# Two-layer transformer trunk: gated feed-forward, retention, latent attention, convolution, adaptive norms

A Trainium2 kernel in Tile, and a series of changes to it. Each change is traced through the code, then its result is given.

The kernel records every matmul, vector, activation and DMA step as an `Op` with tracked reads and writes, then `order()` list-schedules the ops per engine and `emit()` issues them. Weights arrive in units, one per `slot`, are split into high and low parts and multiplied in three matmuls. The matmuls recorded while `prog.main` is set form a chain on PE. PSUM is eight named banks: a `bank()` call without a name rotates through `mmring`, and the attention stages `att0`, `att1`, `att2` are staggered over later slots with `sched`. Beyond that chain, dependencies come mainly from overlapping regions, and in the attention stages `region` tracks a whole bank as one region for every bank except D.

## The inputs

The reference program's inputs, by name, type and shape:

~~~text
x_prompt: float32 [1, 128, 1024]
x_sample: float32 [1, 128, 1024]
cache_mla_ckv: float32 [1, 2, 128, 256]
cache_mla_krope: float32 [1, 2, 128, 32]
state_ret_fwd: float32 [1, 2, 4, 128, 256]
state_ret_bwd: float32 [1, 2, 4, 128, 256]
c: float32 [1, 1024]
c_ctx: float32 [1024]
ada_w: float32 [2, 1024, 9216]
ada_b: float32 [2, 9216]
ffn1_w_in: float32 [2, 1024, 5632]
ffn1_w_out: float32 [2, 2816, 1024]
ffn2_w_in: float32 [2, 1024, 5632]
ffn2_w_out: float32 [2, 2816, 1024]
post_ln_g: float32 [2, 3, 1024]
post_ln_b: float32 [2, 3, 1024]
mix_w_in: float32 [2, 1024, 7968]
conv_w_dw: float32 [2, 31, 512]
conv_b_dw: float32 [2, 512]
conv_ln_g: float32 [2, 512]
conv_ln_b: float32 [2, 512]
conv_w_out: float32 [2, 512, 1024]
ret_decay_fwd: float32 [2, 4]
ret_decay_bwd: float32 [2, 4]
ret_w_out: float32 [2, 1024, 1024]
mla_q_norm: float32 [2, 512]
mla_w_uq: float32 [2, 512, 768]
mla_kv_norm: float32 [2, 256]
mla_w_ukv: float32 [2, 256, 1024]
mla_w_out: float32 [2, 512, 1024]
mix_w_o: float32 [2, 1024, 1024]
~~~

## The kernel

This version passes the check below. Parts that the changes do not touch are left out, as marked.

~~~python
from contextlib import ExitStack
import numpy as np
import concourse.bass as bass
import concourse.tile as tile
from concourse import mybir
F32 = mybir.dt.float32
F32R = mybir.dt.float32r
I32 = mybir.dt.int32
BF16 = mybir.dt.bfloat16
AF = mybir.ActivationFunctionType
ALU = mybir.AluOpType
PSUM = bass.MemoryType.PSUM
P = 128
L = 2
D = 1024
KT = 8
FF = 2816
FT = FF // P
T = 256
TOK = 128
HEADS = 4
ALPHA = (2 * L) ** 0.25
LN_EPS = 1e-5
RMS_EPS = 1e-6
MH = 8
ROPE = 32
SCALE = (64 + 32) ** -0.5
TAPS = 31
HALO = TAPS // 2
PADW = TOK + 2 * HALO
MIX = dict(glu_a=0, glu_g=512, r_q=1024, r_k=1536, r_v=2048, r_g=3072, m_q=4096, m_kv=4608, m_kr=4864, br=4896)
UNIT = 1024
def _swap(d):
    return d ^ 8
def _r(c0, n=P):
    return list(range(c0, c0 + n))
# ... lines 37 to 73 left out
    def br(i, f):
        return ("br", i, f), [(w, k8, _r(MIX["br"] + i * D + f * P))]
    def ret(f):
        return ("ret", f), [("ret_w_out", k8, _r(f * P))]
    def mla(p):
        return ("mla", p), [("mla_w_out", k4, _r((2 * p + i) * P)) for i in range(2)]
# ... lines 80 to 110 left out
def _units():
    out = []
    for l in range(L):
        for seq in (_ffn_units(1), _mix_units(), _ffn_units(2)):
            for key, parts in seq:
                out.append((l, key, parts, sum(len(ks) * len(cols) for _, ks, cols in parts)))
    return out
# ... lines 118 to 132 left out
COLS = {}
def _col_layout():
    at = 0
    for name, n in (("adab", L * 72), ("lng", L * 24), ("lnb", L * 24), ("qn", L * 4), ("kvn", L * 2),
                    ("cg", L * 4), ("cb", L * 4), ("cbias", L * 4), ("cw", L * 4 * TAPS), ("cc", 16), ("dec", L * 8)):
        COLS[name] = (at, n)
        at += n
    return at
NCOL = _col_layout()
def _pack_cols(inp):
    def cols(a):
        return a.reshape(-1, P).T
# ... lines 145 to 153 left out
CONST = {}
def _const_layout():
    at = 0
    for name, n in (("ident", P), ("perm", P), ("cs", 2 * T), ("ctab", TOK), ("stab", TOK), ("dp", TOK), ("dm", TOK),
                    ("ip", TOK), ("im", TOK), ("zf", 1), ("zb", 1)):
        CONST[name] = (at, n)
        at += n
    return at
NCONST = _const_layout()
def _consts():
# ... lines 164 to 183 left out
    parts = {
        "ident": np.eye(P, dtype=f), "perm": perm, "cs": np.concatenate([ev, od], axis=1),
        "ctab": np.tile(cosd, (4, 1)), "stab": np.tile(sind, (4, 1)),
# ... lines 187 to 191 left out
N_RAW = 4
LEADS = dict(lo=160, U=144, sg=8)
T_LEAD = 40
N_HL = 5
N_ADA = 4
ROUNDS = [0, 0, 8, 8, 8, 0, 8, 0, 0, 8, 8, 2, 8, 8, 8, 4, 8, 2]
LEAD = 3
LAST = (3, 5, 7)
HALF = 128
CENTER = ((0, 2), (2, 4), (4, 6), (6, 8))
EARLY = 4
TAIL_F = 7
TAIL_M = 6
D_SLACK = 1000
FIRST = 512
GATE = 2
GATE_C = 14
WORD = 4
PAD = 1000
WAIT = 150
MARGIN = 500
IDLE = 0.4
DEP = {("PE", "PE"): 0, ("DVE", "DVE"): 130, ("ACT", "ACT"): 145, ("ACT", "DVE"): 145, ("DVE", "ACT"): 200}
DEP_ANY = 200
DEP_PE = 350
def _lat(a, b):
    return DEP.get((a, b), DEP_PE if b == "PE" else DEP_ANY)
class Op:
    __slots__ = ("eng", "dur", "fn", "deps", "succ", "late", "due", "chain", "left", "ready", "nbytes", "pad")
    def __init__(self, eng, dur, fn, chain, due, nbytes, pad):
        self.pad = pad
        self.eng, self.dur, self.fn, self.chain, self.due, self.nbytes = eng, dur, fn, chain, due, nbytes
        self.deps, self.succ = set(), []
        self.late, self.left, self.ready = 1e18, 0, 0.0
class Program:
    def __init__(self):
        self.ops, self.writes, self.reads = [], {}, {}
        self.tenants, self.who, self.tiles = {}, {}, {}
        self.banks = set()
        self.main = False
        self.slot = 0
        self.pad = 0
    def region(self, ap):
        if isinstance(ap, str):
            return ap, 0, 1, 0, 1
        name = ap.tensor.name
        if name in self.banks and name not in self.parts:
            return name, 0, P, 0, 512
        if name in self.tenants:
# ... lines 241 to 243 left out
        p0, lo = divmod(ap.offset, row)
        hi = lo + 1 + sum((n - 1) * st for st, n in dims[1:])
        return name, p0, p0 + dims[0][1], lo, hi
    def real(self, ap):
        if not hasattr(ap, "tensor") or ap.tensor.name not in self.tenants:
            return ap
        name = ap.tensor.name
        tag, _, make = self.tenants[name]
        if name not in self.tiles:
            self.tiles[name] = make()
        x = self.tiles[name]
        if x.dtype != ap.dtype:
            x = x.bitcast(ap.dtype)
        return bass.AP(x.tensor, ap.offset, ap.ap)
    def occupy(self, op, i, ap, write):
        if isinstance(ap, str) or ap.tensor.name not in self.tenants:
            return
        name = ap.tensor.name
        tag = self.tenants[name][0]
        cur = self.who.get(tag)
        if cur is None or cur[0] != name:
            assert write and (cur is None or self.tenants[name][1] > self.tenants[cur[0]][1])
            cur = self.who[tag] = (name, cur[2] if cur else [], [])
        cur[2].append(i)
        if write:
            op.deps.update(cur[1])
    def add(self, eng, dur, fn, reads=(), writes=(), nbytes=0):
        i = len(self.ops)
        op = Op(eng, dur, fn, self.main and eng == "PE", self.slot, nbytes, 0 if self.main or eng != "PE" else self.pad)
        self.ops.append(op)
        def hits(table, r):
            return [j for (p0, p1, lo, hi, j) in table.get(r[0], ()) if p0 < r[2] and r[1] < p1 and lo < r[4] and r[3] < hi]
        for ap in writes:
            self.occupy(op, i, ap, True)
        for ap in reads:
            self.occupy(op, i, ap, False)
        for r in map(self.region, reads):
            op.deps.update(hits(self.writes, r))
            self.reads.setdefault(r[0], []).append((*r[1:], i))
        for r in map(self.region, writes):
            op.deps.update(hits(self.writes, r))
            op.deps.update(hits(self.reads, r))
            for table in (self.writes, self.reads):
                table[r[0]] = [x for x in table.get(r[0], ()) if not (r[1] <= x[0] and x[1] <= r[2] and r[3] <= x[2] and x[3] <= r[4])]
            self.writes[r[0]].append((*r[1:], i))
        op.deps.discard(i)
        return op
    def order(self):
        ops = self.ops
        prev, first = None, {}
        for i, op in enumerate(ops):
            if op.chain:
                first.setdefault(op.due, i)
                if prev is not None:
                    op.deps.add(prev)
                prev = i
        slots = sorted(first)
        import bisect
        for i, op in enumerate(ops):
            for d in op.deps:
                ops[d].succ.append(i)
            op.left = len(op.deps)
        end = 1e7
        for i in range(len(ops) - 1, -1, -1):
            op = ops[i]
            late = end
            for j in op.succ:
                late = min(late, ops[j].late - _lat(op.eng, ops[j].eng))
            if not op.chain:
                k = bisect.bisect_right(slots, op.due)
                if k < len(slots) and first[slots[k]] > i:
                    late = min(late, ops[first[slots[k]]].late)
            op.late = late - op.dur
        free, now, later = {}, {}, {}
        for e in ("PE", "DVE", "ACT", "SP", "POOL"):
            free[e], now[e], later[e] = 0.0, [], []
        import heapq
        for i, op in enumerate(ops):
            if not op.left:
                heapq.heappush(later[op.eng], (0.0, i))
        pipe = 0.0
        out = []
        while len(out) < len(ops):
# ... lines 327 to 341 left out
            op = ops[i]
            soon = [(ops[j].late, r) for r, j in later[e] if r < t + op.dur - WAIT and ops[j].late + MARGIN < op.late]
            if soon and not op.nbytes:
                r = min(soon)[1]
                fit = [(ops[j].late, j) for _, j in now[e] if t + ops[j].dur < r + WAIT]
                if fit:
                    heapq.heappush(now[e], (op.late, i))
# ... lines 349 to 351 left out
                    op = ops[i]
                elif r - t < IDLE * op.dur:
                    heapq.heappush(now[e], (op.late, i))
                    free[e] = r
                    continue
            if op.nbytes:
                free[e] = t + 60
                pipe = max(pipe, t + 1300) + op.nbytes / 350.0
                done = pipe + 700
            else:
                free[e] = done = t + op.dur
            out.append((t, i))
            for j in op.succ:
                s = ops[j]
                s.ready = max(s.ready, done + _lat(e, s.eng))
                s.left -= 1
                if not s.left:
                    heapq.heappush(later[s.eng], (s.ready + s.pad, j))
        self.span = max(free.values())
        return [i for _, i in sorted(out)]
    def emit(self):
        for i in self.order():
            self.ops[i].fn()
def _n(ap):
    n = 1
    for _, c in ap.ap[1:]:
        n *= c
    return n
class Recorder:
    def __init__(self, nc, prog):
        self.nc, self.prog, self.gate = nc, prog, []
        self.real = prog.real
    def psum(self, *aps):
        return any(a.tensor.name in self.prog.banks for a in aps if hasattr(a, "tensor"))
    def matmul(self, out, lhsT, rhs, start, stop):
        n = _n(rhs)
        if lhsT.dtype == F32R:
            dur = max(n, 256) / 2.4 + 2.2
        else:
            dur = 2 * max(107, n / 1.2)
        self.prog.add("PE", dur, lambda: self.nc.tensor.matmul(self.real(out), self.real(lhsT), self.real(rhs), start=start, stop=stop), [lhsT, rhs], [out])
    def strips(self, items, start, stop):
        def fn():
            for out, lhsT, rhs in items:
                r = self.nc.tensor.matmul(self.real(out), self.real(lhsT), self.real(rhs), start=start, stop=stop)
            return r
        dur = sum(2 * max(107, _n(rhs) / 1.2) for _, _, rhs in items) / 4 + 70
        self.prog.add("PE", dur, fn, [x for _, a, b in items for x in (a, b)],
                      [o for o, _, _ in items] + ["strips"])
    def transpose(self, out, in_, ident):
        self.prog.add("PE", 214, lambda: self.nc.tensor.transpose(self.real(out), self.real(in_), self.real(ident)), [in_, ident], [out])
    def dve(self, out, ins, fn, fast=False, extra=0, also=()):
        n = max(_n(x) for x in [out] + [a for a in ins if hasattr(a, "tensor")])
        ps = self.psum(out, *ins)
        dur = 68 + n / (1.92 if fast and not ps else 0.96) + extra
        self.prog.add("DVE", dur, fn, [a for a in ins if hasattr(a, "tensor")], [out, *also])
    def tensor_tensor(self, out, in0, in1, op):
        self.dve(out, [in0, in1], lambda: self.nc.vector.tensor_tensor(out=self.real(out), in0=self.real(in0), in1=self.real(in1), op=op))
    def scalar_tensor_tensor(self, out, in0, scalar, in1, op0, op1, accum_out=None):
        kw = {} if accum_out is None else {"accum_out": accum_out}
        self.dve(out, [in0, scalar, in1], lambda: self.nc.vector.scalar_tensor_tensor(
            out=self.real(out), in0=self.real(in0), scalar=self.real(scalar), in1=self.real(in1), op0=op0, op1=op1,
            **kw), False, 60 * hasattr(scalar, "tensor"), list(kw.values()))
    def tensor_scalar(self, out, in0, scalar1, scalar2, op0, op1=None):
        kw = {} if op1 is None else {"op1": op1}
        self.dve(out, [in0, scalar1, scalar2], lambda: self.nc.vector.tensor_scalar(
            out=self.real(out), in0=self.real(in0), scalar1=self.real(scalar1), scalar2=self.real(scalar2), op0=op0, **kw), True, 60 * hasattr(scalar1, "tensor") + 60 * hasattr(scalar2, "tensor"))
    def tensor_copy(self, out, in_):
        self.dve(out, [in_], lambda: self.nc.vector.tensor_copy(self.real(out), self.real(in_)), True)
    def reduce_max(self, out, in_):
        self.dve(out, [in_], lambda: self.nc.vector.reduce_max(self.real(out), self.real(in_), axis=mybir.AxisListType.X))
    def reciprocal(self, out, in_):
        self.dve(out, [in_], lambda: self.nc.vector.reciprocal(self.real(out), self.real(in_)), False, 6 * _n(in_))
    def bn_stats(self, out, in_):
        self.dve(out, [in_], lambda: self.nc.vector.bn_stats(self.real(out), self.real(in_)))
    def bn_aggr(self, out, in_):
        self.dve(out, [in_], lambda: self.nc.vector.bn_aggr(self.real(out), self.real(in_)))
    def memset(self, out, value):
        self.dve(out, [], lambda: self.nc.vector.memset(self.real(out), value), True)
    def activation(self, out, in_, func, bias=None, scale=None, accum_out=None):
        kw = {k: v for k, v in (("bias", bias), ("scale", scale), ("accum_out", accum_out)) if v is not None}
        ptr = [x for x in (bias, scale) if hasattr(x, "tensor")]
        dur = (50 if self.psum(in_) else 95) + max(_n(out), _n(in_)) / 1.2 + 93 * len(ptr) + (60 if accum_out is not None else 0)
        reads, writes = [in_] + ptr, [out] + ([accum_out] if accum_out is not None else [])
        if func in (AF.Tanh, AF.Ln, AF.Silu, AF.Exp):
            reads.append("act_table")
        self.prog.add("ACT", dur, lambda: self.nc.scalar.activation(self.real(out), self.real(in_), func, **{k: self.real(v) for k, v in kw.items()}), reads, writes)
    def table(self, name):
        self.prog.add("ACT", 1300, lambda: self.nc.scalar.preload_act_table_set(name), [], ["act_table"])
    def load(self, out, in_, queue="SP"):
        q = self.nc.sync if queue == "SP" else self.nc.gpsimd
        self.prog.add(queue, 60, lambda: q.dma_start(self.real(out), self.real(in_)), self.gate, [out], P * WORD * _n(out))
    def store(self, out, in_, queue="POOL"):
        q = self.nc.sync if queue == "SP" else self.nc.gpsimd
        self.prog.add(queue, 60, lambda: q.dma_start(self.real(out), self.real(in_)), [in_], [], P * WORD * _n(in_))
FFN_UNITS = 2 * FT + 3 * KT
MIX_UNITS = len(list(_mix_units()))
LAYER = 2 * FFN_UNITS + MIX_UNITS
def _ada_plan():
    f1, m1, f2, l1 = FFN_UNITS, FFN_UNITS + MIX_UNITS, LAYER, LAYER + FFN_UNITS
    parts = [
        ("k", (0, 1), -1, -1),
        ("d", (2, 3, 4, 5, 8), D0, f1 - 4), ("d", (6, 7), f1 + MIXD_A, f1 + MIXD_B), ("k", (2, 3, 4), 6, f1 - 4), ("k", (5,), f1 - 1, f1 - 1),
        ("k", (6, 7), f1 + MIX_A, f1 + MIX_B), ("k", (8,), m1 - 1, m1 - 1),
        ("d", (9, 10, 11, 12, 13, 14, 15, 17), m1 + 6, l1 - 4), ("d", (16,), l1 + MIXD_A, l1 + MIXD_B), ("k", (9, 10), m1 + 6, f2 - 4), ("k", (11,), f2 - 1, f2 - 1),
        ("k", (12, 13), f2 + 6, l1 - 4), ("k", (14, 15), l1 - 1, l1 - 1),
        ("k", (16,), l1 + MIX_A, l1 + MIX_B), ("k", (17,), l1 + MIX_UNITS - 1, l1 + MIX_UNITS - 1)]
    out = []
    for kind, rounds, a, b in parts:
        seq = [(r, x) for r in rounds for x in range(ROUNDS[r] if kind == "d" else KT - ROUNDS[r])]
        out += [(a + (b - a) * (i + 0.5) / len(seq), kind, r, x) for i, (r, x) in enumerate(seq)]
    assert len(out) == L * 9 * KT
    return sorted(out, key=lambda e: e[0])
MIX_A = 2
MIX_B = 60
MIXD_A = 48
MIXD_B = 80
D0 = 7
class Trunk:
    RINGS = dict(raw=(N_RAW, UNIT), hi=(N_HL, UNIT), lo=(N_HL, UNIT), ada=(N_ADA, 1024), T1=(1, 2048), U=(1, 4096),
                 T2=(1, 2048), T3=(1, 2048), T4=(1, 4096), T6=(1, 2048), T7=(1, 1024), CM=(1, 2048), sg=(8, T),
                 tA=(2, T), tB=(2, T), tC=(2, T), w512=(2, 512), aa=(4, 512),
                 s0=(1, 512), acc=(1, 512), adasb=(1, T), A=(2, 16), B=(2, 16), G=(2, 16), ag=(2, 8), **{"as": (4, 16)}, ab=(2, 8),
                 mx=(3, 4), zc=(2, 2), bs=(2, 12), ba=(2, 4), rx=(2, 8), ry=(2, 8), rw=(2, 8),
                 d0=(1, 16), d1=(1, 16), d2=(1, 16), d3=(1, 16), d4=(1, 16))
    SHARED = ("T1", "T2", "T3", "T4", "T6", "T7", "CM")
    BANKS = ("m0", "m1", "m2", "E", "A", "B", "C", "D")
    def __init__(self, ctx, tc, io, scratch):
# ... lines 480 to 484 left out
        self.keep = ctx.enter_context(tc.tile_pool(name="keep", bufs=1))
        ps = ctx.enter_context(tc.tile_pool(name="ps", bufs=1, space=PSUM))
        self.rings, self.shared, self.n_tenants = {}, {}, 0
        self.scratch = scratch
        for tag, (n, w) in self.RINGS.items():
            if tag in self.SHARED:
                continue
            if tag in LEADS:
                self.keep.tile([P, LEADS[tag]], F32, name=f"lead_{tag}")
            x = self.keep.tile([P, n * w], F32, name=f"ring_{tag}")
# ... lines 495 to 498 left out
        self.banks = {b: ps.tile([P, 512], F32, name=f"bank{b}") for b in self.BANKS}
        self.prog.banks = {b.tensor.name for b in self.banks.values()}
        self.prog.parts = {self.banks["D"].tensor.name}
        self.mmring, self.mmi = ("m0", "m1", "m2", "E"), 0
        self.raw, self.hi, self.lo = {}, {}, {}
        self.cur = 0
# ... lines 505 to 518 left out
    def t(self, tag, shape, dt=F32):
        if tag in self.SHARED:
            x = self.tenant(tag, dt)
        else:
            ring = self.rings[tag]
            x = ring[1][ring[0] % len(ring[1])]
            ring[0] += 1
        n = int(np.prod(shape))
        x = x[:, 0:n]
        if len(shape) == 2:
            x = x.rearrange("p (a b) -> p a b", a=shape[0])
        elif len(shape) == 3:
            x = x.rearrange("p (a b c) -> p a b c", a=shape[0], b=shape[1])
        return x if dt == F32 else x.bitcast(dt)
    def tenant(self, tag, dt):
# ... lines 534 to 537 left out
        self.prog.tenants[x.tensor.name] = (tag, self.n_tenants, lambda: self.keep.tile([P, w], dt, tag=tag, name=name))
        return x
    def bank(self, name=None):
        if name is None:
            name = self.mmring[self.mmi % len(self.mmring)]
            self.mmi += 1
        return self.banks[name]
    def cv(self, name, i=0, n=1):
        a, _ = COLS[name]
        return self.cols[:, a + i:a + i + n]
    def kc(self, name):
        a, n = CONST[name]
        return self.const[:, a:a + n]
    def tt(self, out, a, b, op):
        self.nc.tensor_tensor(out=out, in0=a, in1=b, op=op)
    def stt(self, out, a, s, b, op0, op1):
        self.nc.scalar_tensor_tensor(out=out, in0=a, scalar=s, in1=b, op0=op0, op1=op1)
    def ts(self, out, a, s1, s2, op0, op1=None):
        if op1 is None:
            self.nc.tensor_scalar(out=out, in0=a, scalar1=s1, scalar2=None, op0=op0)
        else:
            self.nc.tensor_scalar(out=out, in0=a, scalar1=s1, scalar2=s2, op0=op0, op1=op1)
    def act(self, out, a, f, **kw):
        self.nc.activation(out, a, f, **kw)
    def cuts(self, k, n):
        step = FIRST if k < 4 else n
        return [(a, a + step) for a in range(0, n, step)]
# ... lines 565 to 589 left out
    def mmA(self, ps, i, off, xhi, xlo, start, stop, m=P):
        nc = self.nc
        wh, wl = self.hi[i][:, off:off + m], self.lo[i][:, off:off + m]
        nc.matmul(ps, wh, xhi, start=start, stop=False)
        nc.matmul(ps, wh, xlo, start=False, stop=False)
        nc.matmul(ps, wl, xhi, start=False, stop=stop)
    def mmB(self, ps, i, off, n, xhi, xlo, start, stop):
        nc = self.nc
        wh, wl = self.hi[i][:, off:off + n], self.lo[i][:, off:off + n]
        nc.matmul(ps, xhi, wh, start=start, stop=False)
        nc.matmul(ps, xhi, wl, start=False, stop=False)
        nc.matmul(ps, xlo, wh, start=False, stop=stop)
    def sched(self, delta, fn):
        self.stages.setdefault(self.cur + delta, []).append(fn)
    def slot(self, key, mm, evac=None):
        assert self.units[self.cur][1] == key, (self.units[self.cur][1], key)
        self.prog.slot = self.cur
        self.ensure_split(self.cur + LEAD)
        self.run_bg()
        self.prog.main = True
        mm(self.cur)
        self.prog.main = False
        self.end_slot(evac)
# ... lines 613 to 659 left out
    def ada_take(self):
        self.ada_load()
        buf = self.ada_t.pop(0)
        return buf[0], buf
    def ada_done(self, buf):
        if not (buf[1] and self.ada_closing):
            self.ada_free.append(buf)
            self.ada_load()
    def ada_start(self, q, A):
        nc = self.nc
        ps = self.bank("D")
        for kk in range(4):
            w, buf = self.ada_take()
            for e in range(2):
                k = 2 * kk + e
                nc.strips([(ps[32 * j:32 * j + 32, q * P:(q + 1) * P], self.sil[:, k, :],
                            w[:, (e * 4 + j) * P:(e * 4 + j + 1) * P]) for j in range(4)], k == 0, k == KT - 1)
            self.ada_done(buf)
            self.ada_at += 1
        sb = self.t("adasb", [T])
        self.act(sb[:, 0:P], ps[:, q * P:(q + 1) * P], AF.Copy)
        tp = self.bank("C")[:, 0:P]
        nc.transpose(tp, sb[:, 0:P], self.kc("ident"))
# ... lines 683 to 687 left out
    def ada_piece(self):
        nc = self.nc
        _, kind, r, k = self.plan[self.ada_at]
        self.ada_at += 1
        nd = ROUNDS[r]
        w, buf = self.ada_take()
        bias = self.cv("adab", r * 8, 8)
        dst = self.mod[:, r * 8:(r + 1) * 8, :]
        slot = self.prog.slot
        if kind == "d":
            self.prog.slot = slot + D_SLACK
            if k == 0:
                self.asum[r] = self.t("as", [KT, 2])
            asum, n = self.asum[r], nd * P
            for f in range(UNIT // n):
                wf = w[:, f * n:(f + 1) * n]
                for g in range(2):
                    nc.scalar_tensor_tensor(out=self.junk[:, 0:n] if g == 0 else wf, in0=wf, scalar=1.0,
                                            in1=self.rows[:, g, D - n:], op0=ALU.mult, op1=ALU.mult,
                                            accum_out=asum[:, k * (UNIT // n) + f, g:g + 1])
            if k == nd - 1:
                if r in self.half_done:
                    self.tt(dst, dst, asum, ALU.add)
                else:
                    self.half_done.add(r)
                    out = dst if nd == KT else asum
                    self.tt(out, asum, bias.unsqueeze(2).to_broadcast([P, KT, 2]), ALU.add)
        else:
            if k == 0:
                self.half = 1 - self.half
            ps = self.bank("D")[:, self.half * T:(self.half + 1) * T]
            nc.strips([(ps[32 * j:32 * j + 32], self.sil[:, k, :], w[:, T * j:T * j + T]) for j in range(4)],
                      k == 0, k == KT - nd - 1)
            if k == KT - nd - 1:
                sb = self.t("adasb", [T])
                self.act(sb, ps, AF.Copy)
                tp = self.bank("C")[:, 0:T]
                for b in range(2):
                    nc.transpose(tp[:, b * P:(b + 1) * P], sb[:, b * P:(b + 1) * P], self.kc("ident"))
                src = tp.rearrange("p (b j r) -> p j b r", b=2, j=4)[:, :, :, 0:2]
                if r in self.half_done:
                    add = self.asum[r].rearrange("p (j b) g -> p j b g", j=4)
                else:
                    add = bias.rearrange("p (j b) -> p j b", j=4).unsqueeze(3).to_broadcast([P, 4, 2, 2])
                self.half_done.add(r)
                self.tt(dst.rearrange("p (j b) g -> p j b g", j=4), src, add, ALU.add)
        self.prog.slot = slot
        self.ada_done(buf)
    def mods(self, l, m):
        r = l * 9 + m
        assert all(e[2] != r for e in self.plan[self.ada_at:]), (r, self.cur)
        return self.mod[:, r * 8:(r + 1) * 8, :]
    def mod_cols(self, l, m, prev):
        sh, sc = self.mods(l, m), self.mods(l, m + 1)
        A = self.t("A", [KT, 2])
        g = self.cv("lng", prev * 8, 8).unsqueeze(2).to_broadcast([P, KT, 2])
        b = self.cv("lnb", prev * 8, 8).unsqueeze(2).to_broadcast([P, KT, 2])
        B = self.t("B", [KT, 2])
# ... lines 746 to 749 left out
    def gate_cols(self, l, m, c):
        G = self.t("G", [KT, 2])
        self.ts(G, self.mods(l, m), c, None, ALU.mult)
        return G
    def setup(self):
        nc, io = self.nc, self.io
        self.cols = self.keep.tile([P, NCOL], F32, name="cols")
        self.const = self.keep.tile([P, NCONST], F32, name="const")
        self.mod = self.keep.tile([P, L * 72, 2], F32, name="mod")
        self.sil = self.keep.tile([P, KT, 32], F32, name="sil")
        self.ax = self.keep.tile([P, KT, T], F32, name="ax")
        self.lg = self.keep.tile([P, L * 8], F32, name="lg")
        self.onesD = self.keep.tile([P, P], F32, name="onesD")
        self.ones512 = self.keep.tile([P, P], F32, name="ones512")
        self.junk = self.rings["s0"][2].bitcast(BF16)
        self.hp = self.keep.tile([P, 4, 2, PADW], F32, name="hp")
        self.keep.tile([P, T_LEAD], F32, name="lead_t")
# ... lines 767 to 781 left out
        A = self.t("A", [KT, 2])
# ... lines 783 to 787 left out
        self.next_ax(self.z, None)
    def gated(self, fn):
        self.nc.gate = [self.lo[max(self.lo)]] if self.lo else []
        fn()
        self.nc.gate = []
    def more_ada(self):
        self.ada_limit += 1
        if self.ada_limit == 16 + N_ADA:
            self.ada_limit = 1000
        self.gated(self.ada_load)
# ... lines 798 to 812 left out
        def load():
            self.rows = self.rings[tag][2].rearrange("p (g n) -> p g n", g=2)
            self.nc.load(self.rows, self.io["crow"])
        def silu():
            for g in range(2):
                self.act(self.rows[:, g, :], self.rows[:, g, :], AF.Silu)
# ... lines 819 to 841 left out
    def rsqrt_neg2(self, v, n):
        w = self.t("w512", [512])[:, :n]
        y = self.t("w512", [512])[:, :n]
        self.act(y, v, AF.Ln)
        self.act(y, y, AF.Exp, scale=-0.5)
        return w, y
    def polish(self, v, w, y):
        self.tt(w, y, y, ALU.mult)
        self.tt(w, w, v, ALU.mult)
        self.stt(y, w, 3.0, y, ALU.subtract, ALU.mult)
        return y
# ... lines 853 to 880 left out
    def z_evac(self, f, ps):
        G = self.G
# ... lines 883 to 915 left out
    def ln_acc(self, f):
        acc, z = self.acc, self.z
        sq = self.t("tB", [T])
        self.act(sq, z[:, f, :], AF.Square)
        self.tt(acc[:, 0:T], acc[:, 0:T], z[:, f, :], ALU.add)
        self.tt(acc[:, T:512], acc[:, T:512], sq, ALU.add)
    def ln_finish(self, cols, prev, final=False):
        nc = self.nc
        z = self.z
# ... lines 925 to 944 left out
        def center(a, b):
            self.tt(z[:, a:b, :], z[:, a:b, :], mean.unsqueeze(1).to_broadcast([P, b - a, T]), ALU.subtract)
# ... lines 947 to 952 left out
        def norm(f):
            for a, b in CENTER:
                if a >= EARLY and a == f:
                    center(a, b)
            for c in cuts if f < 1 else [slice(0, T)]:
                self.stt(z[:, f, c], z[:, f, c], -0.5, y[:, c], ALU.mult, ALU.mult)
# ... lines 959 to 972 left out
    def first_four(self, keys, evacs, rest=None):
# ... lines 974 to 985 left out
        for j in range(4):
            self.ensure_split(base + 4 + (j > 0))
            self.end_slot(lambda j=j: evacs[j](pss[j]))
    def proj(self, ps, x, k0=0, ks=KT, off=0, start=True, stop=True):
        def mm(i):
            for k in range(ks):
                self.mmA(ps, i, off + k * P, x[:, k0 + k, 0, :], x[:, k0 + k, 1, :],
                         start and k == 0, stop and k == ks - 1)
        return mm
    def htile(self, f):
        for name, a, n in self.hmap:
            if a <= f < a + n:
                return self.h[name][:, f - a]
    def ffn(self, l, s):
        G = None
# ... lines 1001 to 1003 left out
        def evac_g(f, ps):
            h1 = self.t("tB", [T])
            self.act(h1, ps[:, 0:T], AF.Silu)
            tg[f] = h1
# ... lines 1008 to 1035 left out
                def mm(i):
                    for k in range(n):
                        ht = self.htile(k0 + k)
                        self.mmA(ps[:, 0:T], i, k * P, ht[:, 0, :], ht[:, 1, :], c == 0 and k == 0, c == 2 and k == n - 1)
# ... lines 1040 to 1042 left out
    def mixer(self, l):
# ... lines 1044 to 1109 left out
        def evac_kr(ps):
            krx = self.t("a3", [512])[:, 0:T]
            kx["x"] = krx
            self.act(krx, ps[:, 0:T], AF.Copy)
            nc.store(io["okr"][l], krx[0:ROPE, 0:TOK])
        def rope1():
            krx = kx["x"]
            pp = self.bank("B")
            nc.matmul(pp[:, 0:TOK], self.kc("perm"), krx[:, TOK:T], start=True, stop=True)
            kf = self.t("a2", [512])[:, 0:384]
            self.act(kf[:, 0:TOK], krx[:, 0:TOK], AF.Copy)
            self.act(kf[:, TOK:T], krc, AF.Copy)
            t1 = self.t("tB", [T])
            self.tt(t1[:, 0:TOK], krx[:, TOK:T], self.kc("ctab"), ALU.mult)
# ... lines 1124 to 1127 left out
            kv = kext.rearrange("p (a e) k -> p a e k", e=2)
            self.act(kv[64:128, :, 0, :], kf[64:128].unsqueeze(1).to_broadcast([64, 4, 384]), AF.Copy)
            self.act(kv[0:64, :, 1, :], kf[0:64].unsqueeze(1).to_broadcast([64, 4, 384]), AF.Copy)
        self.sched(2, rope1)
        ps = self.bank()
# ... lines 1133 to 1150 left out
        for f in range(4):
            pa = self.bank()
            self.slot(("ga", f), self.proj(pa[:, 0:T], self.u))
            pg = self.bank()
            self.slot(("gg", f), self.proj(pg[:, 0:T], self.u), lambda: evac_gg(f, pa, pg))
        st = {}
        qx = self.t("T3", [MH, T])
        def mm_uq(ps):
            def mm(i):
                for e in range(2):
                    for k in range(4):
                        self.mmA(ps[:, e * T:(e + 1) * T], i, (e * 4 + k) * P, mq[:, k, 0, :], mq[:, k, 1, :], k == 0, k == 3)
            return mm
        for j in range(4):
            ps = self.bank()
            self.slot(("uq", j), mm_uq(ps), lambda: self.tt(
                qx[:, 2 * j:2 * j + 2, :], ps.rearrange("p (e t) -> p e t", e=2), csr, ALU.mult))
        kp = [self.bank(b) for b in ("m0", "m1", "m2", "E")]
        def mm_ukn(i):
            for p in range(4):
                for k in range(2):
                    self.mmA(kp[p][:, 0:384], i, (p * 2 + k) * P, ckv[:, k, 0, :], ckv[:, k, 1, :], k == 0, k == 1)
        def evac_ukn():
            kext = kx["k"]
            for p in range(4):
                self.act(kext[0:64, 2 * p, :], kp[p][0:64, 0:384], AF.Copy)
                self.nc.tensor_copy(kext[64:128, 2 * p + 1, :], kp[p][64:128, 0:384])
        self.slot(("ukn",), mm_ukn, evac_ukn)
        self.mmring, self.mmi = ("m0", "m1", "m2"), 0
        vm = self.t("T6", [3, 512])
        vp = [self.bank() for _ in range(3)]
        def mm_ukv(i):
            for b in range(3):
                for k in range(2):
                    self.mmB(vp[b], i, k * 512, 512, ckv[:, k, 0, b * P:(b + 1) * P], ckv[:, k, 1, b * P:(b + 1) * P],
                             k == 0, k == 1)
        def evac_ukv():
            for b in range(3):
                self.act(vm[:, b, :], vp[b], AF.Copy)
        self.slot(("ukv",), mm_ukv, evac_ukv)
        catm = self.t("CM", [4, 2, T], F32R)
        def att0(h):
            kext = kx["k"]
            sc = self.bank("AB"[h % 2])
            nc.matmul(sc[:, 0:TOK], qx[:, h, 0:TOK], kext[:, h, 0:TOK], start=True, stop=True)
            nc.matmul(sc[:, TOK:384], qx[:, h, TOK:T], kext[:, h, TOK:384], start=True, stop=True)
            mx = self.t("mx", [4])
            for g, (a, b) in enumerate(((0, TOK), (TOK, 384))):
                nc.reduce_max(mx[:, g:g + 1], sc[:, a:b])
            self.ts(mx[:, 0:2], mx[:, 0:2], -SCALE, None, ALU.mult)
            pr = self.t(f"a{h % 2}", [512])
            for g, (a, b) in enumerate(((0, TOK), (TOK, 384))):
                nc.activation(pr[:, a:b], sc[:, a:b], AF.Exp, bias=mx[:, g:g + 1], scale=SCALE,
                                     accum_out=mx[:, 2 + g:3 + g])
            nc.reciprocal(mx[:, 2:4], mx[:, 2:4])
            self.act(pr[:, 0:TOK], pr[:, 0:TOK], AF.Copy, scale=mx[:, 2:3])
            self.ts(pr[:, TOK:384], pr[:, TOK:384], mx[:, 3:4], None, ALU.mult)
            st["p", h] = pr
        def att1(h):
            pr = st.pop(("p", h))
            tp = self.bank("C")
            for b in range(3):
                nc.transpose(tp[:, b * P:(b + 1) * P], pr[:, b * P:(b + 1) * P], ident)
            pt = self.t(f"a{2 + h % 2}", [512])
            self.act(pt[:, 0:384], tp[:, 0:384], AF.Copy)
            st["t", h] = pt
        def att2(h):
            pt = st.pop(("t", h))
            o = (h % 2) * 64
            if h % 2 == 0:
                st["o"] = self.bank("E")
            po = st["o"][o:o + 64]
            v = lambda b: vm[:, b, h * 64:(h + 1) * 64]
            nc.matmul(po[:, 0:TOK], v(0), pt[:, 0:TOK], start=True, stop=True)
            nc.matmul(po[:, TOK:T], v(1), pt[:, TOK:2 * TOK], start=True, stop=False)
            nc.matmul(po[:, TOK:T], v(2), pt[:, 2 * TOK:3 * TOK], start=False, stop=True)
            if h % 2:
                ps = st["o"][:, 0:T]
                c = catm[:, h // 2, 0, :]
                self.act(c, ps, AF.Copy)
                self.tt(catm[:, h // 2, 1, :], ps, c.bitcast(F32), ALU.subtract)
        for h in range(MH):
            self.sched(h + 4, lambda h=h: att2(h))
        for h in range(MH):
            self.sched(h + 2, lambda h=h: att1(h))
        for h in range(MH):
            self.sched(h, lambda h=h: att0(h))
        qk = self.t("T1", [HEADS, 2, T])
        vr = self.t("T2", [2, D])
        def load_s0(h):
            s0 = self.t("s0", [512]).rearrange("p (d n) -> p d n", d=2)
            nc.load(s0, io["s0"][l, h], "POOL")
            st["s0"] = s0
        def ret0(h):
            gf = self.lg[:, l * 8 + h:l * 8 + h + 1]
            gb = self.lg[:, l * 8 + 4 + h:l * 8 + 5 + h]
# ... lines 1247 to 1256 left out
            for g in range(2):
                c = slice(g * TOK, (g + 1) * TOK)
                nc.matmul(ps[:, c], qk[:, h, 1, c], qk[:, h, 0, c], start=True, stop=True)
            nc.transpose(ps[:, T:384], qk[:, h, 1, 0:TOK], ident)
            sm = self.t("a1", [512])
            self.tt(sm[:, 0:T].rearrange("p (g t) -> p g t", g=2), ps[:, 0:T].rearrange("p (g t) -> p g t", g=2),
                    mk[:, 0:TOK].unsqueeze(1).to_broadcast([P, 2, TOK]), ALU.mult)
            self.act(sm[:, T:384], ps[:, T:384], AF.Copy, scale=zc[:, 0:1])
            self.act(sm[:, 384:512], ps[:, T:384], AF.Copy, scale=zc[:, 1:2])
            qs = self.t("a2", [512])
            self.tt(qs[:, 0:T].rearrange("p (g t) -> p g t", g=2),
                    qk[:, h, 0, TOK:T].unsqueeze(1).to_broadcast([P, 2, TOK]),
                    mk[:, TOK:384].rearrange("p (g t) -> p g t", g=2), ALU.mult)
            st["sm"], st["qs"] = sm, qs
        def ret1(h):
            sm, qs, s0 = st.pop("sm"), st.pop("qs"), st.pop("s0")
            o = self.bank("B")
            v = lambda g: vr[:, g, h * T:(h + 1) * T]
            nc.matmul(o[:, 0:T], sm[:, 0:TOK], v(0), start=True, stop=True)
            nc.matmul(o[:, T:512], sm[:, TOK:T], v(1), start=True, stop=False)
            nc.matmul(o[:, T:512], qs[:, 0:TOK], s0[:, 0, :], start=False, stop=False)
            nc.matmul(o[:, T:512], qs[:, TOK:T], s0[:, 1, :], start=False, stop=True)
            sp = self.bank("C")
            nc.matmul(sp[:, 0:T], sm[:, T:384], v(0), start=True, stop=True)
            nc.matmul(sp[:, T:512], sm[:, 384:512], v(0), start=True, stop=True)
            if h < HEADS - 1:
                load_s0(h + 1)
# ... lines 1284 to 1295 left out
        def evac_rk(h, pq, pk):
            self.act(qk[:, h, 0, :], pq[:, 0:T], AF.Copy)
            self.act(qk[:, h, 1, :], pk[:, 0:T], AF.Copy, scale=128 ** -0.5)
        def bunit(key, nh, bs, last):
            for kp in range(4):
                def mm(i):
                    for g in range(2):
                        for k in range(2):
                            kk = 2 * kp + k
                            self.mmB(bs[g], i, k * 512, 512, self.u[:, kk, 0, g * P:(g + 1) * P],
                                     self.u[:, kk, 1, g * P:(g + 1) * P], kk == 0, kk == KT - 1)
                self.slot((key, nh, kp), mm, last if kp == 3 else None)
# ... lines 1308 to 1314 left out
            def evac_v():
                for g in range(2):
                    self.act(vr[:, g, nh * 512:(nh + 1) * 512], bs[g], AF.Copy)
# ... lines 1318 to 1327 left out
        def br(i, f):
            ps = self.bank()
            def ev():
                s = free.pop(0)
                self.act(s, ps[:, 0:T], AF.Tanh, scale=0.5)
                sg[i, f] = s
            self.slot(("br", i, f), self.proj(ps[:, 0:T], self.u), ev)
# ... lines 1335 to 1368 left out
        def gate(i, f, out, x):
            s = sg.pop((i, f))
            self.stt(out, s, 1.0, x, ALU.add, ALU.mult)
            free.append(s)
# ... lines 1373 to 1382 left out
            def ev():
                add = merge(1, f, ps[:, 0:T])
                if add:
                    add()
            self.slot(("ret", f), self.proj(ps[:, 0:T], catr), ev)
        def two(ps, x):
            def mm(i):
                for e in range(2):
                    for k in range(4):
                        self.mmA(ps[:, e * T:(e + 1) * T], i, (e * 4 + k) * P, x[:, k, 0, :], x[:, k, 1, :], k == 0, k == 3)
            return mm
# ... lines 1394 to 1437 left out
        def cln3():
            self.tt(acc, acc, cst["r"].unsqueeze(1).to_broadcast([P, 4, T]), ALU.mult)
            for f in range(4):
                self.act(acc[:, f, :], acc[:, f, :], AF.Identity, scale=self.cv("cg", l * 4 + f), bias=self.cv("cb", l * 4 + f))
# ... lines 1442 to 1475 left out
            def ev():
                for e in range(2):
                    f = 2 * p + e
                    merge(0, f, ps[:, e * T:(e + 1) * T])()
                    self.act(mh[:, f, :], part[:, f, :], AF.Copy)
                    self.tt(ml[:, f, :], part[:, f, :], mh[:, f, :].bitcast(F32), ALU.subtract)
# ... lines 1482 to 1489 left out
            def mm(i):
                for k in range(KT):
                    self.mmA(ps[:, 0:T], i, k * P, mh[:, k, :], ml[:, k, :], k == 0, k == KT - 1)
            def ev():
                if f == 4:
                    self.ln_shift()
                self.z_evac(f, ps)
# ... lines 1497 to 1513 left out
    def ada_tick(self, i):
        self.ada_closing = i in self.bubbles
        while self.ada_at < len(self.plan) and self.plan[self.ada_at][0] < i + 1:
            self.ada_piece()
# ... lines 1518 to 1535 left out
_SHAPES = {
    "y": (P, KT, T), "ockv": (L, P, 2, TOK), "okr": (L, ROPE, TOK), "ost": (L, HEADS, P, 2, T),
}
def _build(nc, shapes):
    import concourse.bacc as bacc
    io = {}
    for name, shape in shapes.items():
        io[name] = nc.dram_tensor(f"in_{name}", shape, F32, kind="ExternalInput").ap()
    for name, shape in _SHAPES.items():
        io[name] = nc.dram_tensor(f"out_{name}", shape, F32, kind="ExternalOutput").ap()
# ... lines 1546 to 1592 left out
~~~

## The check

Each version is built for the chip and then run in the instruction-level simulator with its race detector on. The run must end, and the outputs must be finite and agree with the reference within bounds. A version can fail by a data race (a PSUM bank conflict among them), a semaphore race, a deadlock, NaN or inf, wrong values, a read of memory that it has not written, or a refusal by the build. The simulator fills memory that was never written with NaN and refuses most reads of bytes that still belong to an earlier tile. Tile gives a tile its slot at its first write; tiles of one tag take their slots in the order in which the code first writes them, while other ready work may be reordered; a deadlock over slots is found when the kernel is built.

## Change 1, to the kernel above

This one passes the check and is taken as given; a later change starts from it.

~~~diff
--- before.py
+++ after.py
@@ -271,6 +271,8 @@
         i = len(self.ops)
         op = Op(eng, dur, fn, self.main and eng == "PE", self.slot, nbytes, 0 if self.main or eng != "PE" else self.pad)
         self.ops.append(op)
+        if op.chain:
+            self.last = i
         def hits(table, r):
             return [j for (p0, p1, lo, hi, j) in table.get(r[0], ()) if p0 < r[2] and r[1] < p1 and lo < r[4] and r[3] < hi]
         for ap in writes:
@@ -390,7 +392,7 @@
         else:
             dur = 2 * max(107, n / 1.2)
         self.prog.add("PE", dur, lambda: self.nc.tensor.matmul(self.real(out), self.real(lhsT), self.real(rhs), start=start, stop=stop), [lhsT, rhs], [out])
-    def strips(self, items, start, stop):
+    def strips(self, items, start, stop, behind=False):
         def fn():
             for out, lhsT, rhs in items:
                 r = self.nc.tensor.matmul(self.real(out), self.real(lhsT), self.real(rhs), start=start, stop=stop)
@@ -459,7 +461,8 @@
     out = []
     for kind, rounds, a, b in parts:
         seq = [(r, x) for r in rounds for x in range(ROUNDS[r] if kind == "d" else KT - ROUNDS[r])]
-        out += [(a + (b - a) * (i + 0.5) / len(seq), kind, r, x) for i, (r, x) in enumerate(seq)]
+        n = 2 if kind == "k" else 1
+        out += [(a + (b - a) * (i // n + 0.5) * n / len(seq), kind, r, x) for i, (r, x) in enumerate(seq)]
     assert len(out) == L * 9 * KT
     return sorted(out, key=lambda e: e[0])
 MIX_A = 2
@@ -717,7 +720,7 @@
                 self.half = 1 - self.half
             ps = self.bank("D")[:, self.half * T:(self.half + 1) * T]
             nc.strips([(ps[32 * j:32 * j + 32], self.sil[:, k, :], w[:, T * j:T * j + T]) for j in range(4)],
-                      k == 0, k == KT - nd - 1)
+                      k == 0, k == KT - nd - 1, not self.ada_closing)
             if k == KT - nd - 1:
                 sb = self.t("adasb", [T])
                 self.act(sb, ps, AF.Copy)
@@ -1165,7 +1168,7 @@
             ps = self.bank()
             self.slot(("uq", j), mm_uq(ps), lambda: self.tt(
                 qx[:, 2 * j:2 * j + 2, :], ps.rearrange("p (e t) -> p e t", e=2), csr, ALU.mult))
-        kp = [self.bank(b) for b in ("m0", "m1", "m2", "E")]
+        kp = [self.bank() for _ in range(4)]
         def mm_ukn(i):
             for p in range(4):
                 for k in range(2):
@@ -1176,7 +1179,9 @@
                 self.act(kext[0:64, 2 * p, :], kp[p][0:64, 0:384], AF.Copy)
                 self.nc.tensor_copy(kext[64:128, 2 * p + 1, :], kp[p][64:128, 0:384])
         self.slot(("ukn",), mm_ukn, evac_ukn)
-        self.mmring, self.mmi = ("m0", "m1", "m2"), 0
+        free = [x for x in kp if x is not self.banks["E"]]
+        self.mmring = ("m0", "m1", "m2")
+        self.mmi = next(i for i in range(3) if self.banks[self.mmring[i]] is free[0])
         vm = self.t("T6", [3, 512])
         vp = [self.bank() for _ in range(3)]
         def mm_ukv(i):
@@ -1216,19 +1221,21 @@
             st["t", h] = pt
         def att2(h):
             pt = st.pop(("t", h))
-            o = (h % 2) * 64
-            if h % 2 == 0:
+            e, pair = h % 2, h // 2
+            if e == 0:
                 st["o"] = self.bank("E")
-            po = st["o"][o:o + 64]
-            v = lambda b: vm[:, b, h * 64:(h + 1) * 64]
+            po = st["o"][:, e * T:(e + 1) * T]
+            v = lambda b: vm[:, b, pair * P:(pair + 1) * P]
             nc.matmul(po[:, 0:TOK], v(0), pt[:, 0:TOK], start=True, stop=True)
             nc.matmul(po[:, TOK:T], v(1), pt[:, TOK:2 * TOK], start=True, stop=False)
             nc.matmul(po[:, TOK:T], v(2), pt[:, 2 * TOK:3 * TOK], start=False, stop=True)
-            if h % 2:
-                ps = st["o"][:, 0:T]
-                c = catm[:, h // 2, 0, :]
-                self.act(c, ps, AF.Copy)
-                self.tt(catm[:, h // 2, 1, :], ps, c.bitcast(F32), ALU.subtract)
+            if e:
+                for a in range(2):
+                    rows = slice(a * 64, a * 64 + 64)
+                    ps = st["o"][rows, a * T:(a + 1) * T]
+                    c = catm[rows, pair, 0, :]
+                    self.act(c, ps, AF.Copy)
+                    self.tt(catm[rows, pair, 1, :], ps, c.bitcast(F32), ALU.subtract)
         for h in range(MH):
             self.sched(h + 4, lambda h=h: att2(h))
         for h in range(MH):
~~~

## Change 2, on top of change 1

~~~diff
--- before.py
+++ after.py
@@ -398,8 +398,10 @@
                 r = self.nc.tensor.matmul(self.real(out), self.real(lhsT), self.real(rhs), start=start, stop=stop)
             return r
         dur = sum(2 * max(107, _n(rhs) / 1.2) for _, _, rhs in items) / 4 + 70
-        self.prog.add("PE", dur, fn, [x for _, a, b in items for x in (a, b)],
+        op = self.prog.add("PE", dur, fn, [x for _, a, b in items for x in (a, b)],
                       [o for o, _, _ in items] + ["strips"])
+        if behind:
+            op.deps.add(self.prog.last)
     def transpose(self, out, in_, ident):
         self.prog.add("PE", 214, lambda: self.nc.tensor.transpose(self.real(out), self.real(in_), self.real(ident)), [in_, ident], [out])
     def dve(self, out, ins, fn, fast=False, extra=0, also=()):
@@ -461,8 +463,7 @@
     out = []
     for kind, rounds, a, b in parts:
         seq = [(r, x) for r in rounds for x in range(ROUNDS[r] if kind == "d" else KT - ROUNDS[r])]
-        n = 2 if kind == "k" else 1
-        out += [(a + (b - a) * (i // n + 0.5) * n / len(seq), kind, r, x) for i, (r, x) in enumerate(seq)]
+        out += [(a + (b - a) * (i + 0.5) / len(seq), kind, r, x) for i, (r, x) in enumerate(seq)]
     assert len(out) == L * 9 * KT
     return sorted(out, key=lambda e: e[0])
 MIX_A = 2
~~~

This change makes strips add a dependency on prog.last when behind is set, and spaces the "k" pieces of _ada_plan singly again. Two things are to be checked: whether prog.last has been set before the first strips call with behind true, and whether the added edge always points to an earlier op, so that order() can place every op.

`_ada_plan` puts the sixteen pieces of rounds 0 and 1 at -1. `ada_start` steps `ada_at` over four of them per block of P columns, so the four blocks that fill D's 512 columns use up all sixteen (its caller is left out); its `strips` call leaves `behind` False. Rounds 2, 3 and 4 have 8 - 8 = 0 "k" pieces, so the first `strips` call that can pass `behind` true comes no earlier than round 5's, at f1 - 1. `FFN_UNITS` is 2 * 22 + 3 * 8 = 68, so that is position 67, and `ada_tick` takes it only when 67 < i + 1. The call of `ada_tick` is left out; with i as the current slot, earlier `slot` calls have by then recorded matmuls under `self.prog.main = True`, each setting `last`.

In the lines printed, `main` is True only around `mm(self.cur)`, and the printed `mm` bodies record ops through just `mmA` and `mmB`. On those lines a strips op is not a chain op and not its own `last`. `i = len(self.ops)` only grows, so `last` is a smaller index, like every other dependency and every `prev` in `order()`. All edges run from lower to higher index; no circle exists, and each op's `left` reaches 0.

Verdict: it passes the check.

Result: the version passed the check.

## Change 3, to the kernel above

~~~diff
--- before.py
+++ after.py
@@ -398,6 +398,13 @@
         dur = sum(2 * max(107, _n(rhs) / 1.2) for _, _, rhs in items) / 4 + 70
         self.prog.add("PE", dur, fn, [x for _, a, b in items for x in (a, b)],
                       [o for o, _, _ in items] + ["strips"])
+    def together(self, items):
+        def fn():
+            for out, lhsT, rhs, start, stop in items:
+                r = self.nc.tensor.matmul(self.real(out), self.real(lhsT), self.real(rhs), start=start, stop=stop)
+            return r
+        dur = sum(2 * max(107, _n(x[2]) / 1.2) for x in items) / 2 + 350
+        self.prog.add("PE", dur, fn, [x for i in items for x in i[1:3]], [i[0] for i in items])
     def transpose(self, out, in_, ident):
         self.prog.add("PE", 214, lambda: self.nc.tensor.transpose(self.real(out), self.real(in_), self.real(ident)), [in_, ident], [out])
     def dve(self, out, ins, fn, fast=False, extra=0, also=()):
@@ -1215,20 +1222,16 @@
             self.act(pt[:, 0:384], tp[:, 0:384], AF.Copy)
             st["t", h] = pt
         def att2(h):
-            pt = st.pop(("t", h))
-            o = (h % 2) * 64
             if h % 2 == 0:
-                st["o"] = self.bank("E")
-            po = st["o"][o:o + 64]
-            v = lambda b: vm[:, b, h * 64:(h + 1) * 64]
-            nc.matmul(po[:, 0:TOK], v(0), pt[:, 0:TOK], start=True, stop=True)
-            nc.matmul(po[:, TOK:T], v(1), pt[:, TOK:2 * TOK], start=True, stop=False)
-            nc.matmul(po[:, TOK:T], v(2), pt[:, 2 * TOK:3 * TOK], start=False, stop=True)
-            if h % 2:
-                ps = st["o"][:, 0:T]
-                c = catm[:, h // 2, 0, :]
-                self.act(c, ps, AF.Copy)
-                self.tt(catm[:, h // 2, 1, :], ps, c.bitcast(F32), ALU.subtract)
+                return
+            pts = [st.pop(("t", h - 1)), st.pop(("t", h))]
+            po = self.bank("E")[:, 0:T]
+            nc.together([(po[e * 64:e * 64 + 64, c], vm[:, b, (h - 1 + e) * 64:(h + e) * 64],
+                          pts[e][:, b * TOK:(b + 1) * TOK], b < 2, b != 1)
+                         for b, c in ((0, slice(0, TOK)), (1, slice(TOK, T)), (2, slice(TOK, T))) for e in range(2)])
+            c = catm[:, h // 2, 0, :]
+            self.act(c, po, AF.Copy)
+            self.tt(catm[:, h // 2, 1, :], po, c.bitcast(F32), ALU.subtract)
         for h in range(MH):
             self.sched(h + 4, lambda h=h: att2(h))
         for h in range(MH):
~~~

This change makes att2 do nothing for even heads and, at odd heads, issue both heads' matmuls as one together op with interleaved partition halves of bank E. Two things are to be checked: whether the start flags keep each half's accumulation over b = 1 and b = 2 intact, and whether the pt of head h - 1 is still unchanged when att2(h) reads it.

The items run b = 0, 1, 2 with e = 0, 1 inside each. For b = 1 both halves have `start=True`, and for b = 2 neither has. The second start writes rows 64:128, quadrants 2 and 3; the Trainium skill's page "PSUM — Partial Sum Buffer" says the clearing covers only the quadrants written. Rows 0:64 keep their bits, so b = 2 adds to b = 1 in each half. The flags are right.

`att1` puts its result in `pt = self.t(f"a{2 + h % 2}", [512])`, and `st["t", h]` keeps a view of it. `RINGS` has no a2 of its own; `aa=(4, 512)` has four slots, one for each of the names a0 to a3 (the lines that split it are left out), so all even heads share a2. `att1` of head h + 1 is scheduled at delta h + 3, and `att2(h)` at h + 4. Take h = 1: at delta 4 `att1(2)` rewrites a2, and at delta 5 `att2(1)` reads it through `pts[0]` as head 0's probabilities.

The tracker sees write then read and orders them so, without a race. Heads 0, 2 and 4 multiply their values by the probabilities of heads 2, 4 and 6, and `catm` takes those sums.

Verdict: it gives wrong values.

Result: the version gave wrong values.

~~~text
output 0 (1, 128, 1024): relative error 3.268e-01 (under 2e-2 is asked for); farthest at (0, 55, 357): 0.7342333793640137 for 2.4720685482025146
output 1 (1, 128, 1024): relative error 5.755e-01 (under 2e-2 is asked for); farthest at (0, 104, 240): 2.349954128265381 for -1.0666135549545288
output 2 (1, 2, 128, 256): relative error 1.450e-01 (under 2e-2 is asked for); farthest at (0, 1, 81, 87): -1.7199102640151978 for 0.8713263273239136
output 3 (1, 2, 128, 32): relative error 1.444e-01 (under 2e-2 is asked for); farthest at (0, 1, 81, 26): 0.7109966278076172 for 1.6705362796783447
output 4 (1, 2, 4, 128, 256): relative error 1.461e-01 (under 2e-2 is asked for); farthest at (0, 1, 3, 18, 37): -3.2662901878356934 for -1.6839057207107544
[cut]
~~~

## Change 4, to the kernel above

~~~diff
--- before.py
+++ after.py
@@ -1216,11 +1216,11 @@
             st["t", h] = pt
         def att2(h):
             pt = st.pop(("t", h))
-            o = (h % 2) * 64
-            if h % 2 == 0:
+            e, pair = h % 2, h // 2
+            if e == 0:
                 st["o"] = self.bank("E")
-            po = st["o"][o:o + 64]
-            v = lambda b: vm[:, b, h * 64:(h + 1) * 64]
+            po = st["o"][:, e * T:(e + 1) * T]
+            v = lambda b: vm[:, b, pair * P:(pair + 1) * P]
             nc.matmul(po[:, 0:TOK], v(0), pt[:, 0:TOK], start=True, stop=True)
             nc.matmul(po[:, TOK:T], v(1), pt[:, TOK:2 * TOK], start=True, stop=False)
             nc.matmul(po[:, TOK:T], v(2), pt[:, 2 * TOK:3 * TOK], start=False, stop=True)
~~~

This change makes att2 multiply each head's pt by the pair's 128 columns of vm into that head's half of bank E, leaving the copy to catm as it was. Two things are to be checked: whether columns 0:T of E hold each head's result in its own 64 rows when copied, and whether the second head's start=True leaves the first head's sums in place.

`v` now takes `vm[:, b, pair * P:(pair + 1) * P]`, so each matmul writes 128 rows: 0:64 from the even head's values and 64:128 from the odd head's, all weighted by one head's `pt`. The even head fills columns 0:256 of E, the odd head columns 256:512. The copy still reads `ps = st["o"][:, 0:T]`, which is all 128 rows of the even head's half. Its rows 64:128 hold the odd head's values under the even head's probabilities. The odd head's own result, in rows 64:128 of columns 256:512, is read by no line of `att2`.

The odd head's `start=True` clears the written bits of the bank and not its data, as the Trainium skill's page "PSUM — Partial Sum Buffer" states. The even head's groups are complete by then, because E is tracked as one region and its matmuls keep recorded order. Columns 0:256 therefore stay as the even head left them.

For all four pairs, `self.act(c, ps, AF.Copy)` and the subtraction put the wrong product into rows 64:128 of `catm`, so heads 1, 3, 5 and 7 are wrong.

Verdict: it gives wrong values.

Result: the version gave wrong values.

~~~text
output 0 (1, 128, 1024): relative error 3.656e-01 (under 2e-2 is asked for); farthest at (0, 35, 919): -0.6931074857711792 for 1.5760917663574219
output 1 (1, 128, 1024): relative error 6.384e-01 (under 2e-2 is asked for); farthest at (0, 82, 315): 1.8649779558181763 for -1.7592226266860962
output 2 (1, 2, 128, 256): relative error 1.641e-01 (under 2e-2 is asked for); farthest at (0, 1, 21, 182): 4.33706521987915 for 1.1564241647720337
output 3 (1, 2, 128, 32): relative error 1.660e-01 (under 2e-2 is asked for); farthest at (0, 1, 88, 12): 1.3113301992416382 for 0.3952786326408386
output 4 (1, 2, 4, 128, 256): relative error 1.618e-01 (under 2e-2 is asked for); farthest at (0, 1, 3, 9, 54): 6.499362945556641 for 4.8608317375183105
[cut]
~~~
